# A change to a kernel

A Trainium2 kernel in raw Bass. Each change is traced through the code before it is run; then its result is given, and at the end why.

## The inputs

From the reference program:

~~~python
D_MODEL = 1024
BATCH = 1
SEQ = 256
DEPTH = 2
HEAD_DIM = 64
N_Q_HEADS = 8
N_KV_HEADS = 2
GQA_GROUP = N_Q_HEADS // N_KV_HEADS
ATTN_WIDTH = N_Q_HEADS * HEAD_DIM
KV_WIDTH = N_KV_HEADS * HEAD_DIM
QKV_COLS = ATTN_WIDTH + 2 * KV_WIDTH
CONV_WIDTH = D_MODEL - ATTN_WIDTH
IN_COLS = QKV_COLS + 3 * CONV_WIDTH
D_FF = 2752
BLOCK = 128
WINDOW = 128
N_BUCKETS = 32
MAX_DISTANCE = 128
GRID_W = 64
ROPE_THETA = 10000.0
SHORT_K = 3
HYENA_EMB = 33
HYENA_FILTER_WIDTH = 64
HYENA_MIN_DECAY = math.log(1e-2) / 0.3
HYENA_MAX_DECAY = math.log(1e-2) / 1.5
EPS = 1e-6
NEG_INF = -1e30
N_EVEN = (DEPTH + 1) // 2
N_ODD = DEPTH // 2
N_HEADS = D_MODEL // HEAD_DIM
A_HEADS = N_HEADS // 2
A_BRANCHES = ((128, 1), (512, 4), (2048, 16))
B_HEADS = N_HEADS - A_HEADS
B_Q_RANK = D_MODEL // 4
IDX_HEADS = 8
IDX_DIM = 32
TOPK_MAX = 256
C_HEADS = N_HEADS
C_KV_HEADS = C_HEADS // 8
C_WINDOW = 128
D_FF_2 = 2816
NUM_BUCKETS = 32
MAX_DISTANCE_2 = 2048
N_EVEN_2 = (DEPTH + 1) // 2
def setup_inputs(seed=0):
    out = dict(first_inputs(seed))
    for name, value in second_inputs(seed + 1).items():
        if name != "x":
            out[name + "_2"] = value
    return out
def setup_inputs(seed=0):
    import zlib
    import numpy as np
    out = dict(_drawn_inputs(seed))
    spreads = {}
    factors = {'rel_table': 2.869,
     'a_qk_g': 8.0,
     'a_sink': 8.0,
     'b_conv_b': 5.644,
     'c_qk_g': 8.0,
     'd_conv_b': 3.372,
     'd_f_b1': 3.349,
     'd_f_b2': 3.477,
     'd_f_b3': 3.146,
     'd_f_freq': 4.665,
     'final_g_2': 2.867,
     'hyb_cq_g_2': 4.24,
     'swa_sinks_2': 4.274}
    for name, (base, spread) in spreads.items():
        noise = np.random.default_rng([zlib.crc32(name.encode()), seed]).standard_normal(out[name].shape)
        drawn = base * np.exp(spread * noise) if base else spread * noise
        out[name] = __import__('jax').numpy.asarray(drawn.astype(out[name].dtype))
    for name, factor in factors.items():
        out[name] = (out[name] * factor).astype(out[name].dtype)
    return out
~~~

## The kernel

This version passes the check below. Parts that the changes do not touch are left out, as marked.

~~~python
import math
from contextlib import ExitStack
import numpy as np
import concourse.bass as bass
from concourse import mybir
F32 = mybir.dt.float32
BF16 = mybir.dt.bfloat16
ALU = mybir.AluOpType
ACT = mybir.ActivationFunctionType
AX = mybir.AxisListType
P = 128
D = 1024
KD = D // P
S = 256
TT = S // P
NFF = 22
FPAD = NFF * P
HD = 64
# ... lines 19 to 21 left out
SCALE = HD ** -0.5
# ... lines 23 to 26 left out
MODR = 4
AHEAD = 2
LAG = 2
# ... lines 30 to 47 left out
PAR_AT, PAR_W = offsets(PAR)
CST_AT, CST_W = offsets(CST)
CST0_AT, CST0_W = offsets(CST0)
STAGES = [("ffn", 66), ("ab", 26), ("ffn", 66), ("ffn", 66), ("cd", 26), ("ffn", 66),
          ("ffn", 66), ("hy", 33), ("ffn", 66), ("ffn", 66), ("sw", 18), ("ffn", 66)]
FIRST = []
# ... lines 54 to 60 left out
    cut = [len(blocks) * s // slots for s in range(slots + 1)]
    return [blocks[cut[s]:cut[s + 1]] for s in range(slots)]
MOD_AT = {0: [[]] + spread(2, 8, 20) + [[]], 2: [[]] + spread(8, 11, 20) + [[]],
# ... lines 64 to 66 left out
    if kind in ("ab", "cd"):
# ... lines 68 to 74 left out
MIXERS = {
    "ab": dict(chunks=18, values={5}, heads=attention_heads("ab")),
    "cd": dict(chunks=18, values={5}, heads=attention_heads("cd")),
    "hy": dict(chunks=23, values={8, 9, 10, 11, 18, 19, 20, 21},
# ... lines 79 to 84 stand in the diff
        def sb(name, shape, dt=F32):
            return ctx.enter_context(nc.sbuf_tensor(name, shape, dt))
        def sem(name):
            return ctx.enter_context(nc.semaphore(name))
# ... lines 89 to 91 left out
        modw = sb("modw", [P, MODR, D])
        condb = sb("condb", [P, D])
        macc = sb("macc", [P, 2, KD])
        ones = sb("ones", [P, P])
        x = sb("x", [P, KD, S])
        sq = sb("sq", [P, KD, S])
        proj = sb("proj", [P, 23, S])
# ... lines 99 to 105 left out
        biasT = sb("biasT", [P, 16, 384])
# ... lines 107 to 110 left out
        rs = sb("rs", [P, S])
        gu = sb("gu", [P, 2, 2, S])
        rsT = sb("rsT", [P, TT])
        rsI = sb("rsI", [P, TT])
        prob = sb("prob", [P, 2, TT, S])
        probT = sb("probT", [P, 2, TT * S])
        mx = sb("mx", [P, 2, TT])
        nbias = sb("nbias", [P, 2, TT])
        den = sb("den", [P, 2, TT])
# ... lines 120 to 132 stand in the diff
        zc = qb
        neg_sink = sb("neg_sink", [P, 24])
        spare = proj[:].rearrange("p c s -> p (c s)")
# ... lines 136 to 148 left out
        sqh = sq
# ... lines 150 to 153 left out
        acc = ctx.enter_context(nc.psum_tensor("acc", [P, 4 * 512], F32))
        pw = [ctx.enter_context(nc.psum_tensor(f"pw{i}", [P, 512], F32)) for i in range(LAG + 1)]
        pssq = ctx.enter_context(nc.psum_tensor("pssq", [P, 512], F32))
        def sink_col(i):
            o = PAR_AT["sinkA"][0]
            return par_s[:, o + i:o + i + 1]
        def pa(name, i=0, w=1, rows=P):
            o, _ = PAR_AT[name]
            return par_s[0:rows, o + i:o + i + w]
        def cs(name, i=0, w=None, rows=P):
            o, full = CST_AT[name]
            return cst_s[0:rows, o + i:o + i + (full if w is None else w)]
# ... lines 166 to 168 left out
        accv = acc[:].rearrange("p (k s) -> p k s", s=S)
        land_load = [sem(f"land_load{i}") for i in range(LAND)]
        hi_ready, lo_ready = sem("hi_ready"), sem("lo_ready")
        triple_used = sem("triple_used")
        mod_load = [sem(f"mod_load{i}") for i in range(MODR)]
        mod_used = sem("mod_used")
        cond_in = sem("cond_in")
        taps_out = sem("taps_out")
        sums_set = sem("sums_set")
        spectrum_ready = sem("spectrum_ready")
# ... lines 179 to 185 stand in the diff
        scaled, sum_ready, rsT_mm, rsT_ready = sem("scaled"), sem("sum_ready"), sem("rsT_mm"), sem("rsT_ready")
        sq_ready, ssq_ready = sem("sq_ready"), sem("ssq_ready")
        affine_ready, h_hi_ready, h_ready = sem("affine_ready"), sem("h_hi_ready"), sem("h_ready")
        gu_ready, silu_done, gated_ready = sem("gu_ready"), sem("silu_done"), sem("gated_ready")
        a_hi_ready, act_ready = sem("a_hi_ready"), sem("act_ready")
        x_updated, acc_done = sem("x_updated"), sem("acc_done")
        proj_mm, proj_evac = sem("proj_mm"), sem("proj_evac")
        mix_mm, mix_dve, mix_act = sem("mix_mm"), sem("mix_dve"), sem("mix_act")
        qk_ready, mask_ready = sem("qk_ready"), sem("mask_ready")
# ... lines 195 to 200 stand in the diff
        nf = np_ = nh = 0
        for i, (kind, _) in enumerate(STAGES):
            if kind == "ffn":
                ffn_no[i] = nf
                nf += 1
# ... lines 206 to 212 stand in the diff
        BIAS_IN = {"ab": 16, "hy": 48, "sw": 64}
        ROOT = {}
        for i, (kind, _) in enumerate(STAGES):
            ROOT["norm", i] = len(ROOT) + 1
            if kind == "cd":
# ... lines 218 to 223 left out
        def seen(kind, tt):
            return P if kind in ("hy", "sw") and tt == 0 else S
        block = ctx.enter_context(nc.Block())
        @block.sync
        def _(sp):
# ... lines 229 to 249 left out
            sp.dma_start(par_s[:, PAR_FIRST:PAR_W], par[:, PAR_FIRST:PAR_W]).then_inc(rest_in, 16)
            sp.dma_start(oh_s[0:33, :], cst0[0:33, 0:HOT]).then_inc(cst0_in, 16)
# ... lines 252 to 257 stand in the diff
                        load_triple(t, t % LAND)
                    if i == 0 and n == 1:
                        sp.dma_start(cst_s[:], cst).then_inc(cst_in, 16)
                    if i == 2 and n == 0:
                        sp.wait_ge(ssq_ready, 3)
                        sp.dma_start(late_s, cst0[:, HOT:CST0_W]).then_inc(decay_in, 16)
            sp.wait_ge(affine_ready, KD * (6 + 1))
            sp.dma_start(out, h).then_inc(out_saved, 16)
            sp.wait_ge(out_saved, 16)
        @block.gpsimd
# ... lines 268 to 275 stand in the diff
            pool.wait_ge(rows_saved, 64)
            for sets, before in (([(0, 0, 8)], None), ([(1, 0, 8), (2, 8, 8)], "cd"), ([(3, 0, 16)], "hy")):
                if before is not None:
                    pool.wait_ge(scores_ready, head_no[STAGE_OF[before]] + len(MIXERS[before]["heads"]))
                for which, at, count in sets:
                    pool.dma_start(biasT[:, at:at + count, :],
                                   bass.AP(scratch, which * 16 * 512, [[1, P], [512, count], [1, 384]])
                                   ).then_inc(bias_in, 16)
            pool.wait_ge(bias_in, 64)
        @block.tensor
        def _(pe):
            mm = nc.tensor.matmul
            def await_triple(t, blocks=3):
                pe.wait_ge(lo_ready, 3 * t + blocks)
            def product(o, lhs, rhs, start, stop):
                mm(o, lhs[0], rhs[0], start=start, stop=False, skip_group_check=True)
                mm(o, lhs[0], rhs[1], start=False, stop=False, skip_group_check=True)
                return mm(o, lhs[1], rhs[0], start=False, stop=stop, skip_group_check=True)
            def weights(t, b, i, j, n=P):
                return [r[:, t % RING, b, i * n + j.start:i * n + j.stop] for r in (ring_hi, ring_lo)]
            def hidden(k, j=slice(0, S)):
                return [h_hi[:, k, j], h_lo[:, k, j]]
# ... lines 298 to 327 left out
            def sumsq_of_sum(n):
                pe.wait_ge(sum_ready, n - 5)
                mm(pssq[:, 0:S], ones[:], sq[:, 0, :], start=True, stop=True).then_inc(ssq_ready, 1)
            def turn_root(n):
                pe.wait_ge(root_ready, ROOT["norm", n])
                for tt in range(TT):
                    m = mm(pssq[:, tt:tt + 1], rs[0:1, tt * P:(tt + 1) * P], ones[0:1, 0:1], start=(tt == 0), stop=True,
                           skip_group_check=True)
                m.then_inc(rsT_mm, 1)
# ... lines 337 to 427 left out
            def attention(i, kind):
# ... lines 429 to 465 left out
                def values(n):
                    qc, a, kc, vc, bias, masked, _, oc = heads[n]
# ... lines 468 to 472 left out
                    for kt in range(TT):
                        q0 = S - seen(kind, 0) if kt else 0
                        m = mm(acc[64 * a:64 * a + 64, o + q0:o + S], proj[:, vc, kt * P + 64 * a:kt * P + 64 * a + 64],
                               probT[:, g % 2, kt * S:(kt + 1) * S - q0], start=(kt == 0), stop=(kt == TT - 1),
                               skip_group_check=True)
# ... lines 478 to 485 left out
            def project_out(i, kind):
                lead = STAGES[i][1] - KD
                pe.wait_ge(o_evac, (head_no[i] + len(MIXERS[kind]["heads"])) // 2)
                for j in range(KD):
                    c = lead + j
                    t = FIRST[i] + c // 3
                    await_triple(t, c % 3 + 1)
                    for k in range(KD):
                        m = product(accv[:, j, :], weights(t, c % 3, k, slice(0, P)), hidden(k),
                                    start=(k == 0 and j % 2 == 0), stop=(k == KD - 1))
                        if k == 0 and j in (2, 4, 6):
# ... lines 497 to 502 stand in the diff
                if step == 2:
                    pe.wait_ge(spectrum_ready, 1)
# ... lines 505 to 511 stand in the diff
                pe.wait_ge(mix_dve, 4)
                for tt in range(TT):
                    for ct in range(4):
                        o = tt * 512 + ct * P
                        m = nc.tensor.transpose(acc[:, o:o + P], zc[:, ct, tt * P:(tt + 1) * P], cs("ident"))
# ... lines 517 to 520 left out
                for ct in range(4):
                    o = pw[ct // 2][:, (ct % 2) * S:(ct % 2 + 1) * S]
                    for n, (src, tab) in enumerate(((YR, "Ci"), (YN, "Si"))):
                        for jt in range(TT):
                            m = mm(o, src[:, jt, ct * P:(ct + 1) * P], cs(tab, jt * S, S),
                                   start=(n == jt == 0 and ct % 2 == 0), stop=(n == 1 and jt == TT - 1),
                                   skip_group_check=True)
                m.then_inc(mix_mm, 1)
            def indexer(i):
# ... lines 530 to 551 left out
                for r in range(4):
                    tt, hc = r // 2, r % 2
                    pe.wait_ge(mix_act, 2 + r)
                    for b in range(4):
# ... lines 556 to 562 stand in the diff
                    sumsq(i)
                if kind == "ffn":
                    ffn(i)
                    continue
# ... lines 567 to 577 stand in the diff
                    for c in range(5):
                        m = mm(accv[:, c, :], cs("rot"), proj[:, c, :], start=(c % 2 == 0), stop=True, skip_group_check=True)
# ... lines 580 to 584 left out
                project_out(i, kind)
            sumsq(NSTAGE)
# ... lines 587 to 593 stand in the diff
            def bias_rows():
                act.wait_ge(rest_in, 16)
                for which, n in enumerate((8, 8, 8, 16)):
                    act.wait_ge(filt_mm, which + 1)
                    fn(f_rows[0:n, which, :], acc[0:n, which * 512:(which + 1) * 512], ACT.Copy, scale=8.0).then_inc(rows_ready, 1)
            def filter_layer(l):
                act.wait_ge(filt_dve, l + 1)
                fn(fh(l), ft(0), ACT.Sin).then_inc(filt_act, 1)
# ... lines 602 to 607 left out
            def inverse_root(dst, src, scale, step):
                act.wait_ge(mix_mm, step)
                fn(dst, src, ACT.Ln, scale=scale, bias=eps_col[:, 0:1]).then_inc(ln_done, 1)
                inverse_roots.append(step)
                act.wait_ge(ln_done, len(inverse_roots))
                fn(dst, dst, ACT.Exp, scale=-0.5).then_inc(root_ready, 1)
# ... lines 614 to 616 left out
            def squares(n):
                for k in range(KD):
                    act.wait_ge(x_updated if n else x_in, KD * (n - 1) + k + 1 if n else 16)
                    fn(sq[:, k, :], x[:, k, :], ACT.Square).then_inc(sq_ready, 1)
            def norm_deferred(n):
                kind = STAGES[n][0]
                warm(ACT.Sqrt)
                late = STAGES[n - 1][0] == "ffn"
                if late:
# ... lines 626 to 632 stand in the diff
                        for q in (k - 1, k):
                            fn(sq[:, q, :], x[:, q, :], ACT.Square).then_inc(sq_ready, 1)
                if late:
                    split_high(AFTER[n - 1] - 1 + AHEAD, blocks=(2,))
                if kind == "ffn":
# ... lines 638 to 662 left out
            def split_high(t, blocks=range(3)):
                if t >= NT:
                    return
                act.wait_ge(land_load[t % LAND], 16 * (t // LAND + 1))
                if t >= RING:
                    act.wait_ge(triple_used, t - RING + 1)
                for b in blocks:
                    fn(ring_hi[:, t % RING, b, :], land[:, t % LAND, b, :], ACT.Copy).then_inc(hi_ready, 1)
            def silu(f, j):
                if deferred(i):
                    act.wait_ge(scaled, (f - 4) * NFF + j + 1)
                    fn(sig[:, j % 2, :], sig[:, j % 2, :], ACT.Silu).then_inc(silu_done, 1)
                else:
                    act.wait_ge(gu_ready, f * NFF + j + 1)
                    fn(sig[:, j % 2, :], pw[j % (LAG + 1)][:, 0:S], ACT.Silu).then_inc(silu_done, 1)
                act.wait_ge(gated_ready, f * NFF + j + 1)
                fn(a_hi[:, j % (LAG + 1), :], act_in[:, j % 2, :], ACT.Copy).then_inc(a_hi_ready, 1)
                if j < NFF - 1 and (j or not deferred(i)):
                    split_high(FIRST[i] + j + AHEAD)
# ... lines 682 to 693 stand in the diff
                        if i == 2 and j - 1 in LAYER_AT:
                            filter_layer(LAYER_AT.index(j - 1))
# ... lines 696 to 699 left out
                for c in range(MIXERS[kind]["chunks"]):
                    if c % 3 == 0:
                        split_high(FIRST[i] + c // 3 + AHEAD)
                    if kind == "cd" and c == 7:
                        root("filter", norm_c)
# ... lines 705 to 713 stand in the diff
                    inverse_root(rs[:], accv[:, 0, :], 1.0 / 256, 7)
                    act.wait_ge(mix_mm, 8)
                    fn(qb[:].rearrange("p c s -> p (c s)"), acc[:, 1024:2048], ACT.Copy)
                    fn(proj[:, 12:14, :].rearrange("p c s -> p (c s)"), acc[:, 0:512], ACT.Copy)
                    act.wait_ge(rsT_ready, 1)
# ... lines 719 to 728 left out
                heads = MIXERS[kind]["heads"]
                for n in range(len(heads) + 1):
                    g = head_no[i] + n
                    if n < len(heads):
# ... lines 733 to 736 left out
                        for tt in range(TT):
                            w = seen(kind, tt)
                            ins = fn(prob[:, g % 2, tt, 0:w], pw[g % 2][:, tt * S:tt * S + w], ACT.Exp, scale=SCALE,
                                     bias=nbias[:, g % 2, tt:tt + 1], accum_out=den[:, g % 2, tt:tt + 1])
# ... lines 741 to 754 left out
        def _(dve):
            v = nc.vector
            steps = [0]
            def done(ins):
                steps[0] += 1
                ins.then_inc(dve_step, 1)
                dve.wait_ge(dve_step, steps[0])
# ... lines 762 to 764 left out
            def reciprocal(dst, src, scale):
                done(v.tensor_scalar(dst, src, scale, EPS, ALU.mult, ALU.add))
                v.reciprocal(dst, dst).then_inc(recip_ready, 1)
            def sinks():
# ... lines 769 to 855 left out
            def norm(n):
# ... lines 857 to 872 left out
                for k in range(KD + 2):
# ... lines 874 to 876 left out
                    if k >= 2 and n < NSTAGE:
                        c = k - 2
                        dve.wait_ge(h_hi_ready, KD * n + c + 1)
                        if n < 6:
                            ins = v.scalar_tensor_tensor(h_lo[:, c, :], h[:, c, :], modT[:, 3 * n, c:c + 1], h_hi[:, c, :],
                                                         ALU.add, ALU.subtract)
                        else:
                            ins = v.tensor_tensor(h_lo[:, c, :], h[:, c, :], h_hi[:, c, :], ALU.subtract)
# ... lines 885 to 887 left out
            def split_low(t, blocks=range(3)):
                if t >= NT:
                    return
                for b in blocks:
                    dve.wait_ge(hi_ready, 3 * t + b + 1)
                    v.tensor_tensor(ring_lo[:, t % RING, b, :], land[:, t % LAND, b, :], ring_hi[:, t % RING, b, :],
                                    ALU.subtract).then_inc(lo_ready, 1)
            def split_output(c, n):
                done(v.tensor_copy(h_hi[:, c:c + n, :], sq[:, c:c + n, :]))
                done(v.tensor_tensor(h_lo[:, c:c + n, :], sq[:, c:c + n, :], h_hi[:, c:c + n, :], ALU.subtract))
# ... lines 898 to 922 left out
            def ffn(i):
# ... lines 924 to 951 left out
                gated(NFF - 1)
            def head_norms(i, kind, step):
# ... lines 954 to 962 stand in the diff
                for c in range(5):
                    v.tensor_tensor(sqh[:, c, :], accv[:, c, :], cs("sin"), ALU.mult)
                    ins = v.tensor_tensor(proj[:, c, :], proj[:, c, :], cs("cos"), ALU.mult)
                done(ins)
                v.tensor_tensor(proj[:, 0:5, :], proj[:, 0:5, :], sqh[:, 0:5, :], ALU.add).then_inc(qk_ready, 1)
            def short_conv(dst, src, w, b, n):
                for c in range(n):
                    ins = v.tensor_scalar(dst[:, c, :], src[:, c, :], pa(w, n + c), pa(b, c), ALU.mult, ALU.add)
                done(ins)
                for c in range(n):
                    ins = v.scalar_tensor_tensor(dst[:, c, 1:S], src[:, c, 0:S - 1], pa(w, c), dst[:, c, 1:S], ALU.mult, ALU.add)
                done(ins)
                for c in range(n):
# ... lines 976 to 987 stand in the diff
                v.tensor_tensor(zc[:], ucv[:, 4:8, :], ucv[:, 8:12, :], ALU.mult).then_inc(mix_dve, 1)
                dve.wait_ge(mix_mm, 5)
                UR = acc[:, 0:1024].rearrange("p (t c) -> p t c", t=TT)
                UI = acc[:, 1024:2048].rearrange("p (t c) -> p t c", t=TT)
# ... lines 992 to 998 left out
                for c in range(4):
                    ins = v.scalar_tensor_tensor(sq[:, 4 + c, :], zc[:, c, :], pa("skip", c),
# ... lines 1001 to 1005 left out
            def topk(i):
# ... lines 1007 to 1009 left out
                for k in range(2):
                    ins = v.scalar_tensor_tensor(sqh[:, k, :], proj[:, 12 + k, :], pa("hcq", k), rs[:], ALU.mult, ALU.mult)
# ... lines 1012 to 1015 left out
                for r in range(4):
                    tt, hc = r // 2, r % 2
                    dve.wait_ge(mix_act, 3 + r)
                    for b in range(4):
                        ins = v.scalar_tensor_tensor(msk[:, tt, :], relu[:, r % 2, b, :], widx[:, tt, 4 * hc + b:4 * hc + b + 1],
# ... lines 1021 to 1033 left out
            def attention(i, kind):
                heads = MIXERS[kind]["heads"]
# ... lines 1036 to 1061 left out
                for n in range(len(heads) + 3):
# ... lines 1063 to 1067 left out
                    if m >= 1 and m % 2 == 1 and m < len(heads):
                        g = head_no[i] + m
                        dve.wait_ge(pv_done, g + 1)
                        o = 1024 + (g // 2 % 2) * 512
# ... lines 1072 to 1077 stand in the diff
                    if (g, k) == (0, KD - 1):
                        dve.wait_ge(par_in, 16)
                    mod_block(g, k)
                    if (g, k) == (1, 3):
                        dve.wait_ge(ssq_ready, 1)
                        done(v.tensor_scalar(rs[:], pssq[:, 0:S], 1.0 / D, EPS, ALU.mult, ALU.add))
                        v.reciprocal(rs[:], rs[:]).then_inc(recip_ready, 1)
            for i, (kind, blocks) in enumerate(STAGES):
                norm(i)
                if kind == "ab":
                    sinks()
                if kind == "ffn":
# ... lines 1090 to 1095 stand in the diff
                        project_evac(i, kind)
                    for t in range(FIRST[i], FIRST[i] + (0 if deferred(i) else early)):
                        split_low(t + AHEAD)
# ... lines 1099 to 1107 stand in the diff
                        hyena(i)
                    if kind == "hy":
                        topk(i)
                    for t in range(FIRST[i] + early + AHEAD, AFTER[i]):
# ... lines 1112 to 1117 left out
def _constants():
# ... lines 1119 to 1159 left out
    seen = (d <= 128).astype(int) + (d % 4 == 0) + (d % 16 == 0)
    seen = np.where(rel > 0, 0, seen)
# ... lines 1162 to 1188 left out
        put(name, np.concatenate([a[src][0].T, a[src][0].T], axis=0))
# ... lines 1190 to 1207 left out
def _stream(a):
# ... lines 1209 to 1211 left out
    def tiles(w):
        n = w.shape[1] // P
        return w.reshape(KD, P, n, P).transpose(2, 1, 0, 3).reshape(n, P, D)
    def ffn(t, w1, w3, w2):
# ... lines 1216 to 1224 left out
    def heads(w, axis, n):
        shape = list(w.shape)
        shape[axis:axis + 1] = [n, HD]
        return np.take(w.reshape(shape), halves(n), axis=axis).reshape(w.shape)
    order = iter(((0, 0), (0, 1), (1, 0), (1, 1)))
    order2 = iter(((0, 0), (0, 1), (1, 0), (1, 1)))
    for i, (kind, _) in enumerate(STAGES):
        t = FIRST[i]
        if kind == "ffn":
            e = next(order if i < 6 else order2)
            s = "" if i < 6 else "_2"
            ffn(t, a["ffn_w1" + s][e], a["ffn_w3" + s][e], a["ffn_w2" + s][e])
            continue
# ... lines 1238 to 1244 stand in the diff
            aux = np.zeros((1, P, D), f)
            aux[0, :, 0:512] = a["hyb_wq_idx_2"][0].reshape(2, P, 256).transpose(1, 0, 2).reshape(P, 512)
            aux[0, :, 512:576] = w[:, 2848:2856].reshape(KD, P, 8).transpose(1, 0, 2).reshape(P, 64)
            parts = [tiles(np.concatenate([w[:, :2816]] + [w[:, 2816:2848]] * 4, axis=1)),
                     a["hyb_wq_b_2"][0].reshape(2, P, 512).transpose(1, 0, 2).reshape(1, P, D), aux,
# ... lines 1250 to 1256 stand in the diff
            flat[at:at + len(part)] = part
            at += len(part)
        assert at - 3 * t == STAGES[i][1]
# ... lines 1260 to 1278 left out
~~~

## The check

Each version is built for the chip and then run in the instruction-level simulator with its race detector on. The run must end, and the outputs must be finite and agree with the reference within bounds. A version can fail by a data race, a semaphore race, a deadlock, NaN or inf, wrong values, a read of memory that it has not written, or a refusal by the build. The simulator fills memory that was never written with NaN and refuses most reads of bytes that still belong to an earlier tile.

## Change 1, to the kernel above

~~~diff
--- before.py
+++ after.py
@@ -79,6 +79,14 @@
                heads=attention_heads("hyA") + attention_heads("hyB")),
     "sw": dict(chunks=10, values={9}, heads=attention_heads("sw")),
 }
+PAIRS = {
+    "ab": [(18 + c, 4, 5, (c, c + 4), (c, c + 4), c) for c in range(4)],
+    "sw": [(c, 8, 9, (c, c + 8), (8 + c, 16 + c), c) for c in range(8)],
+}
+CHUNKS = {
+    "ab": [0, 1, 2, 3, 4, 5] + [c + g for g in range(4) for c in (10, 14, 6)],
+    "sw": [8, 9] + list(range(8)),
+}
 def build(nc, stream, wmod, par, cst, cst0, xT, crow, out):
     scratch = nc.dram_tensor("bias_rows", (4, 16, 512), F32)
     with ExitStack() as ctx:
@@ -120,13 +128,20 @@
         esink = sb("esink", [P, 2, TT])
         KR = sb("KR", [P, TT, 512])
         KI = sb("KI", [P, TT, 512])
+        nb = sb("nb", [P, 2, 4])
+        dn = sb("dn", [P, 2, 4])
+        es = sb("es", [P, 2, 4])
         msk = sb("msk", [P, TT, S])
-        zeros = sb("zeros", [P, 512], BF16)
         top8 = sb("top8", [P, 2, 8])
         widx = sb("widx", [P, TT, 8])
         warmed = sb("warmed", [1, 1])
         eps_col = sb("eps_col", [P, 1])
         h = proj[:, 0:KD, :]
+        o_hi = modw[:].rearrange("p k n -> p (k n)")[:, 0:KD * P].bitcast(BF16).rearrange("p (k s) -> p k s", s=S)
+        o_lo = modw[:].rearrange("p k n -> p (k n)")[:, KD * P:2 * KD * P].bitcast(BF16).rearrange("p (k s) -> p k s", s=S)
+        pb = [prob[:], KR[:].rearrange("p t (a s) -> p t a s", a=2)]
+        def backwards(c):
+            return bass.AP(proj[:].tensor, proj[:, c, P - 1:P].offset, [[proj[:].ap[0][0], P], [P, TT], [-1, P]])
         oh_s = biasT[:].rearrange("p h c -> p (h c)")[:, 0:HOT]
         late_s = sq[:].rearrange("p k s -> p (k s)")[:, 0:CST0_W - HOT]
         wide = biasT[:].rearrange("p h c -> p (h c)")
@@ -179,7 +194,7 @@
         decay_in = sem("decay_in")
         mod_done = sem("mod_done")
         par_in, rest_in, cst_in, cst0_in, x_in = sem("par_in"), sem("rest_in"), sem("cst_in"), sem("cst0_in"), sem("x_in")
-        zeros_set = sem("zeros_set")
+        ones_set = sem("ones_set")
         cond_done = sem("cond_done")
         filt_mm, filt_dve, filt_act = sem("filt_mm"), sem("filt_dve"), sem("filt_act")
         rows_ready, rows_saved, bias_in = sem("rows_ready"), sem("rows_saved"), sem("bias_in")
@@ -195,6 +210,9 @@
         scores_ready, nb_ready, exp_done, p_ready = sem("scores_ready"), sem("nb_ready"), sem("exp_done"), sem("p_ready")
         pT_ready, ptb_ready, pv_done, o_evac = sem("pT_ready"), sem("ptb_ready"), sem("pv_done"), sem("o_evac")
         dve_step = sem("dve_step")
+        pair_s, pair_b, pair_e, pair_n = sem("pair_s"), sem("pair_b"), sem("pair_e"), sem("pair_n")
+        pair_t, pair_c, pair_v = sem("pair_t"), sem("pair_c"), sem("pair_v")
+        pair_oh, pair_o, conv_done = sem("pair_oh"), sem("pair_o"), sem("conv_done")
         recip_ready, root_ready, ln_done = sem("recip_ready"), sem("root_ready"), sem("ln_done")
         out_saved = sem("out_saved")
         ffn_no, proj_no, head_no = {}, {}, {}
@@ -206,7 +224,12 @@
             else:
                 proj_no[i], head_no[i] = np_, nh
                 np_ += MIXERS[kind]["chunks"]
-                nh += len(MIXERS[kind]["heads"])
+                nh += 0 if kind in PAIRS else len(MIXERS[kind]["heads"])
+        pair_no, n_pairs = {}, 0
+        for i, (kind, _) in enumerate(STAGES):
+            if kind in PAIRS:
+                pair_no[i] = n_pairs
+                n_pairs += len(PAIRS[kind])
         NSTAGE = len(STAGES)
         STAGE_OF = {kind: i for i, (kind, _) in enumerate(STAGES)}
         AFTER = [FIRST[i] + -(-blocks // 3) for i, (_, blocks) in enumerate(STAGES)]
@@ -252,6 +275,8 @@
             for i, (kind, blocks) in enumerate(STAGES):
                 mods = MOD_AT[i] if i in MOD_AT else []
                 for n, t in enumerate(range(FIRST[i] + AHEAD, AFTER[i] + AHEAD)):
+                    if n == 1 and i in MOD_AT and i and STAGES[i - 1][0] != "ffn":
+                        sp.wait_ge(triple_used, FIRST[i])
                     for g, k in mods[n] if n < len(mods) else []:
                         load_mod(g, k)
                     if t < NT:
@@ -268,8 +293,7 @@
         def _(pool):
             g = nc.gpsimd
             g.memset(eps_col[:], EPS)
-            g.memset(ones[:], 1.0)
-            g.memset(zeros[:], 0.0).then_inc(zeros_set, 1)
+            g.memset(ones[:], 1.0).then_inc(ones_set, 1)
             pool.wait_ge(rows_ready, 4)
             for which, n in enumerate((8, 8, 8, 16)):
                 pool.dma_start(scratch[which, 0:n, :], f_rows[0:n, which, :]).then_inc(rows_saved, 16)
@@ -497,6 +521,135 @@
                             m.then_inc(acc_done, 1)
                     if c % 3 == 2 or j == KD - 1:
                         m.then_inc(triple_used, 1)
+            def bank_of(kind, n):
+                if kind == "sw" and n < 6:
+                    return (pw[0][:], pw[1][:], acc[:, 0:512], acc[:, 512:1024], acc[:, 1024:1536], acc[:, 1536:2048])[n]
+                return (pw[0][:], pw[1][:])[n % 2]
+            def chunk(i, kind, n):
+                t, b = FIRST[i] + n // 3, n % 3
+                bank = bank_of(kind, n)
+                await_triple(t, b + 1)
+                if kind == "ab" and n >= 2:
+                    pe.wait_ge(proj_evac, proj_no[i] + n - 1)
+                if kind == "sw" and n >= 6:
+                    pe.wait_ge(proj_evac, proj_no[i] + (1, 6, 7, 8)[n - 6])
+                if CHUNKS[kind][n] in MIXERS[kind]["values"]:
+                    for tt in range(TT):
+                        for k in range(KD):
+                            m = product(bank[:, tt * P:(tt + 1) * P], hidden(k, slice(tt * P, (tt + 1) * P)),
+                                        weights(t, b, k, slice(0, P)), start=(tt == 0 and k == 0), stop=(k == KD - 1))
+                            if n and b == tt == k == 0:
+                                m.then_inc(triple_used, 1)
+                else:
+                    for k in range(KD):
+                        if n == 0:
+                            pe.wait_ge(h_ready, KD * i + k + 1)
+                        m = product(bank[:, 0:S], weights(t, b, k, slice(0, P)), hidden(k),
+                                    start=(k == 0), stop=(k == KD - 1))
+                        if n and b == k == 0:
+                            m.then_inc(triple_used, 1)
+                m.then_inc(proj_mm, 1)
+            def pair_scores(i, kind, p):
+                qc, kc, vc, bias, _, oc = PAIRS[kind][p]
+                g = pair_no[i] + p
+                if g:
+                    pe.wait_ge(pair_b, g)
+                for tt in range(TT):
+                    w = seen(kind, tt)
+                    for a in range(2):
+                        m = mm((pw[2], pssq)[a][:, tt * S:tt * S + w], proj[64 * a:64 * a + 64, qc, tt * P:(tt + 1) * P],
+                               proj[64 * a:64 * a + 64, kc, 0:w], start=(tt == 0), stop=True, skip_group_check=True)
+                m.then_inc(pair_s, 1)
+            def pair_turn(i, kind, p):
+                g = pair_no[i] + p
+                pe.wait_ge(pair_n, g + 1)
+                if g:
+                    pe.wait_ge(pair_c, g)
+                for a in range(2):
+                    for kt in range(TT):
+                        for tt in range(TT):
+                            if kt * P >= seen(kind, tt):
+                                continue
+                            o = a * 512 + kt * S + tt * P - (S - seen(kind, 0) if kt else 0)
+                            m = mm(acc[:, o:o + P], pb[g % 2][:, a, tt, kt * P:(kt + 1) * P], cs("anti"),
+                                   start=(kt == tt == 0), stop=True, skip_group_check=True)
+                m.then_inc(pair_t, 1)
+            def pair_values(i, kind, p):
+                qc, kc, vc, bias, _, oc = PAIRS[kind][p]
+                g = pair_no[i] + p
+                pe.wait_ge(pair_c, g + 1)
+                if g >= 2:
+                    pe.wait_ge(pair_o, g - 1)
+                o = 1024 + g % 2 * 512
+                for kt in range(TT):
+                    q0 = S - seen(kind, 0) if kt else 0
+                    for a in range(2):
+                        m = mm(acc[64 * a:64 * a + 64, o + q0:o + S], proj[:, vc, kt * P + 64 * a:kt * P + 64 * a + 64],
+                               probT[:, a, kt * S:(kt + 1) * S - q0], start=(kt == 0), stop=(kt == TT - 1),
+                               skip_group_check=True)
+                m.then_inc(pair_v, 1)
+            def merge(i, kind):
+                lead, last = STAGES[i][1] - KD, PAIRS[kind][-1][-1]
+                first = [k for k in range(KD) if k != last]
+                g = pair_no[i] + len(PAIRS[kind])
+                def out(j, ks):
+                    n = lead + j
+                    t, b = FIRST[i] + n // 3, n % 3
+                    await_triple(t, b + 1)
+                    for k in ks:
+                        m = product(accv[:, j, :], weights(t, b, k, slice(0, P)), [o_hi[:, k, :], o_lo[:, k, :]],
+                                    start=(k == first[0] and j % 2 == 0), stop=(k == last))
+                        if k == first[0] and j in (2, 4, 6):
+                            m.then_inc(acc_done, 1)
+                    if last in ks and (b == 2 or j == KD - 1):
+                        m.then_inc(triple_used, 1)
+                pe.wait_ge(pair_o, g - 1)
+                if kind == "ab":
+                    pe.wait_ge(conv_done, 4)
+                out(0, first)
+                out(1, first)
+                pe.wait_ge(pair_o, g)
+                out(0, [last])
+                out(1, [last])
+                for j in range(2, KD):
+                    out(j, first + [last])
+            def mixer_sw(i):
+                for n in range(6):
+                    if n == 3:
+                        sumsq_of_sum(i)
+                    chunk(i, "sw", n)
+                turn_root(i)
+                pe.wait_ge(rsT_ready, 2)
+                pe.wait_ge(bias_in, 64)
+                for p in range(10):
+                    if p < 4:
+                        chunk(i, "sw", 6 + p)
+                    if p < 8:
+                        pe.wait_ge(proj_evac, proj_no[i] + (2, 3, 4, 5, 7, 8, 9, 10)[p])
+                        pair_scores(i, "sw", p)
+                    if p >= 2:
+                        pair_values(i, "sw", p - 2)
+                    if 1 <= p <= 8:
+                        pair_turn(i, "sw", p - 1)
+                merge(i, "sw")
+            def mixer_ab(i):
+                for n in range(7):
+                    chunk(i, "ab", n)
+                head_norms(1)
+                for n in range(7, 11):
+                    chunk(i, "ab", n)
+                pe.wait_ge(qk_ready, 1)
+                pe.wait_ge(bias_in, 16)
+                for p in range(6):
+                    if p < 4:
+                        pair_scores(i, "ab", p)
+                        for n in range(11 + 2 * p, min(13 + 2 * p, 18)):
+                            chunk(i, "ab", n)
+                    if p >= 2:
+                        pair_values(i, "ab", p - 2)
+                    if 1 <= p <= 4:
+                        pair_turn(i, "ab", p - 1)
+                merge(i, "ab")
             def head_norms(step):
                 if step == 1:
                     pe.wait_ge(rows_ready, 4)
@@ -505,7 +658,7 @@
                 pe.wait_ge(mix_dve, step)
                 for c in range(5):
                     m = mm(accv[:, c, :], cs("blk"), sqh[:, c, :], start=(c % 2 == 0), stop=True, skip_group_check=True)
-                    if c == 0:
+                    if c == 0 and step == 2:
                         m.then_inc(triple_used, 1)
                 m.then_inc(mix_mm, 1)
             def long_conv():
@@ -556,7 +709,7 @@
                         m = mm(acc[:, b * 512:b * 512 + S], proj[32 * b:32 * b + 32, 12 + hc, tt * P:(tt + 1) * P],
                                proj[32 * b:32 * b + 32, 22, :], start=True, stop=True)
                     m.then_inc(mix_mm, 1)
-            pe.wait_ge(zeros_set, 1)
+            pe.wait_ge(ones_set, 1)
             sumsq(0)
             for i, (kind, blocks) in enumerate(STAGES):
                 if i and not deferred(i):
@@ -567,11 +720,14 @@
                 if kind == "ab":
                     pe.wait_ge(cst_in, 16)
                     filter_start()
+                    mixer_ab(i)
+                    continue
+                if kind == "sw":
+                    mixer_sw(i)
+                    continue
                 if kind == "cd":
                     filter_spectrum()
                 project(i, kind)
-                if kind == "ab":
-                    head_norms(1)
                 if kind == "cd":
                     head_norms(2)
                     pe.wait_ge(mix_dve, 3)
@@ -587,7 +743,7 @@
         @block.scalar
         def _(act):
             fn = nc.scalar.activation
-            act.wait_ge(zeros_set, 1)
+            act.wait_ge(ones_set, 1)
             fn(warmed[:], ones[0:1, 0:1], ACT.Silu)
             act.wait_ge(cond_in, 16)
             fn(condb[:], condb[:], ACT.Silu).then_inc(cond_done, 1)
@@ -626,7 +782,7 @@
                     split_high(AFTER[n - 1] - 1 + AHEAD, blocks=(0, 1))
                 for k in range(KD):
                     act.wait_ge(x_updated, KD * (n - 1) + k + 1)
-                    if k == 0 and STAGES[n - 1][0] != "ffn":
+                    if k == 0 and STAGES[n - 1][0] not in PAIRS and STAGES[n - 1][0] != "ffn":
                         act.wait_ge(triple_used, AFTER[n - 1])
                     fn(h_hi[:, k, :], x[:, k, :], ACT.Copy, scale=pa("ng2", (n - 6) * KD + k)).then_inc(h_hi_ready, 1)
                     if k % 2:
@@ -682,12 +838,83 @@
             squares(0)
             root(("norm", 0), rs[:])
             split_high(0)
+            def pair_exp(i, kind, p):
+                sinks, g = PAIRS[kind][p][4], pair_no[i] + p
+                act.wait_ge(pair_b, g + 1)
+                for a in range(2):
+                    for tt in range(TT):
+                        q, w = 2 * a + tt, seen(kind, tt)
+                        fn(pb[g % 2][:, a, tt, 0:w], pb[g % 2][:, a, tt, 0:w], ACT.Exp, scale=-1.0, bias=nb[:, g % 2, q:q + 1],
+                           accum_out=dn[:, g % 2, q:q + 1])
+                for a in range(2):
+                    ins = fn(es[:, g % 2, 2 * a:2 * a + 2], nb[:, g % 2, 2 * a:2 * a + 2], ACT.Exp, bias=sink_col(sinks[a]))
+                ins.then_inc(pair_e, 1)
+            def pair_copy(i, kind, p):
+                g, w = pair_no[i] + p, seen(kind, 0) + S
+                act.wait_ge(pair_t, g + 1)
+                if g:
+                    act.wait_ge(pair_v, g)
+                for a in range(2):
+                    ins = fn(probT[:, a, 0:w], acc[:, a * 512:a * 512 + w], ACT.Copy)
+                ins.then_inc(pair_c, 1)
+            def pair_out(i, kind, p):
+                g, oc = pair_no[i] + p, PAIRS[kind][p][-1]
+                act.wait_ge(pair_v, g + 1)
+                o = 1024 + g % 2 * 512
+                fn(o_hi[:, oc, :], acc[:, o:o + S], ACT.Copy).then_inc(pair_oh, 1)
+            def mixer_sw(i):
+                t = FIRST[i] + 2
+                split_high(t)
+                split_high(t + 1)
+                for p in range(11):
+                    if p >= 3:
+                        pair_out(i, "sw", p - 3)
+                    if p < 8:
+                        pair_exp(i, "sw", p)
+                    if 1 <= p <= 8:
+                        pair_copy(i, "sw", p - 1)
+                    if p in (1, 3, 5):
+                        split_high(t + 2 + p // 2)
+                split_high(t + 5)
+            def mixer_ab(i):
+                t = FIRST[i] + 2
+                def evac(n):
+                    act.wait_ge(proj_mm, proj_no[i] + n + 1)
+                    fn(proj[:, CHUNKS["ab"][n], :], pw[n % 2][:, 0:S], ACT.Copy).then_inc(proj_evac, 1)
+                for n in range(7):
+                    if n % 3 == 0:
+                        split_high(t + n // 3)
+                    evac(n)
+                inverse_root(sqh[:, 0:5, :], accv[:, 0:5, :], 1.0 / HD, 1)
+                for n in range(7, 11):
+                    evac(n)
+                    if n == 9:
+                        split_high(t + 3)
+                for p in range(7):
+                    if p < 4:
+                        for n in range(11 + 2 * p, min(13 + 2 * p, 18)):
+                            evac(n)
+                    if p >= 3:
+                        pair_out(i, "ab", p - 3)
+                    if p < 4:
+                        pair_exp(i, "ab", p)
+                    if 1 <= p <= 4:
+                        pair_copy(i, "ab", p - 1)
+                    if p < 3:
+                        split_high(t + 4 + p)
+                split_high(t + 7)
+                split_high(t + 8)
             for i, (kind, blocks) in enumerate(STAGES):
                 norm(i)
                 if i == 0:
                     split_high(1)
                 if kind == "ab":
                     bias_rows()
+                    mixer_ab(i)
+                    continue
+                if kind == "sw":
+                    mixer_sw(i)
+                    continue
                 if kind == "ffn":
                     for j in range(NFF):
                         silu(ffn_no[i], j)
@@ -705,9 +932,8 @@
                     if not deferred(i):
                         act.wait_ge(proj_mm, proj_no[i] + c + 1)
                         fn(proj[:, c, :], pw[c % 2][:, 0:S], ACT.Copy).then_inc(proj_evac, 1)
-                if kind in ("ab", "cd"):
-                    inverse_root(sqh[:, 0:5, :], accv[:, 0:5, :], 1.0 / HD, 1 if kind == "ab" else 2)
                 if kind == "cd":
+                    inverse_root(sqh[:, 0:5, :], accv[:, 0:5, :], 1.0 / HD, 2)
                     act.wait_ge(mix_mm, 4)
                     fn(ztok.rearrange("p t c -> p (t c)"), acc[:, 0:1024], ACT.Copy).then_inc(mix_act, 1)
                 if kind == "hy":
@@ -954,9 +1180,16 @@
                 dve.wait_ge(proj_evac, proj_no[i] + 5)
                 v.tensor_tensor(sqh[:, 0:5, :], proj[:, 0:5, :], proj[:, 0:5, :], ALU.mult).then_inc(mix_dve, 1)
                 r = sqh[:, 0:5, :]
+                if kind == "ab":
+                    split_low(FIRST[i] + 3)
                 dve.wait_ge(root_ready, ROOT[kind])
                 g = "aqg" if kind == "ab" else "cqg"
-                v.scalar_tensor_tensor(proj[:, 0:4, :], proj[:, 0:4, :], pa(g, 0), r[:, 0:4, :], ALU.mult, ALU.mult)
+                if kind == "ab":
+                    for c in range(4):
+                        v.scalar_tensor_tensor(backwards(18 + c), proj[:, c, :].rearrange("p (t s) -> p t s", t=TT), pa(g, 0),
+                                               r[:, c, :].rearrange("p (t s) -> p t s", t=TT), ALU.mult, ALU.mult)
+                else:
+                    v.scalar_tensor_tensor(proj[:, 0:4, :], proj[:, 0:4, :], pa(g, 0), r[:, 0:4, :], ALU.mult, ALU.mult)
                 return v.scalar_tensor_tensor(proj[:, 4, :], proj[:, 4, :], pa(g, 1), r[:, 4, :], ALU.mult, ALU.mult)
             def rope():
                 dve.wait_ge(mix_mm, 3)
@@ -976,12 +1209,6 @@
                     ins = v.scalar_tensor_tensor(dst[:, c, 0:S - 1], src[:, c, 1:S], pa(w, 2 * n + c), dst[:, c, 0:S - 1],
                                                  ALU.mult, ALU.add)
                 done(ins)
-            def gated_conv(i):
-                dve.wait_ge(proj_evac, proj_no[i] + 18)
-                done(v.tensor_tensor(zc[:], proj[:, 10:14, :], proj[:, 14:18, :], ALU.mult))
-                short_conv(sq[:, 4:8, :], zc, "bcw", "bcb", 4)
-                done(v.tensor_tensor(sq[:, 4:8, :], sq[:, 4:8, :], proj[:, 6:10, :], ALU.mult))
-                split_output(4, 4)
             def hyena(i):
                 dve.wait_ge(proj_evac, proj_no[i] + 18)
                 short_conv(ucv, proj[:, 6:18, :], "dcw", "dcb", 12)
@@ -1072,6 +1299,101 @@
                         oc = heads[m][7]
                         done(v.tensor_copy(h_hi[:, oc, :], acc[:, o:o + S]))
                         v.tensor_tensor(h_lo[:, oc, :], acc[:, o:o + S], h_hi[:, oc, :], ALU.subtract).then_inc(o_evac, 1)
+            def pair_bias(i, kind, p):
+                bias, sinks, g = PAIRS[kind][p][3], PAIRS[kind][p][4], pair_no[i] + p
+                dve.wait_ge(pair_s, g + 1)
+                if g >= 2:
+                    dve.wait_ge(pair_t, g - 1)
+                for a in range(2):
+                    for tt in range(TT):
+                        q, w = 2 * a + tt, seen(kind, tt)
+                        ins = v.tensor_tensor_reduce(pb[g % 2][:, a, tt, 0:w], (pw[2], pssq)[a][:, tt * S:tt * S + w],
+                                                     biasT[:, bias[a], (1 - tt) * P:(1 - tt) * P + w], -SCALE,
+                                                     neg_sink[:, sinks[a]:sinks[a] + 1], ALU.add, ALU.min,
+                                                     nb[:, g % 2, q:q + 1])
+                ins.then_inc(pair_b, 1)
+            def pair_normal(i, kind, p):
+                g = pair_no[i] + p
+                dve.wait_ge(pair_e, g + 1)
+                done(v.tensor_tensor(dn[:, g % 2, :], dn[:, g % 2, :], es[:, g % 2, :], ALU.add))
+                done(v.reciprocal(dn[:, g % 2, :], dn[:, g % 2, :]))
+                for a in range(2):
+                    for tt in range(TT):
+                        q, w = 2 * a + tt, seen(kind, tt)
+                        ins = v.tensor_scalar(pb[g % 2][:, a, tt, 0:w], pb[g % 2][:, a, tt, 0:w], dn[:, g % 2, q:q + 1], None, ALU.mult)
+                ins.then_inc(pair_n, 1)
+            def pair_out(i, kind, p):
+                g, oc = pair_no[i] + p, PAIRS[kind][p][-1]
+                dve.wait_ge(pair_oh, g + 1)
+                o = 1024 + g % 2 * 512
+                v.tensor_tensor(o_lo[:, oc, :], acc[:, o:o + S], o_hi[:, oc, :], ALU.subtract).then_inc(pair_o, 1)
+            def mixer_sw(i):
+                t, n0 = FIRST[i] + 2, proj_no[i]
+                def evac(n):
+                    dve.wait_ge(proj_mm, n0 + n + 1)
+                    bank = (pw[0][:], pw[1][:], acc[:, 0:512], acc[:, 512:1024], acc[:, 1024:1536], acc[:, 1536:2048])[n] if n < 6 else pw[n % 2][:]
+                    c = CHUNKS["sw"][n]
+                    if n == 1:
+                        for tt in range(TT):
+                            ins = v.tensor_scalar(proj[:, c, tt * P:(tt + 1) * P], bank[:, tt * P:(tt + 1) * P], rsT[:, tt:tt + 1],
+                                                  None, ALU.mult)
+                    elif n == 0:
+                        ins = v.tensor_tensor(proj[:, c, :], bank[:, 0:S], rs[:], ALU.mult)
+                    else:
+                        ins = v.tensor_tensor(backwards(c), bank[:, 0:S].rearrange("p (t s) -> p t s", t=TT),
+                                              rs[:].rearrange("p (t s) -> p t s", t=TT), ALU.mult)
+                    ins.then_inc(proj_evac, 1)
+                evac(0)
+                evac(2)
+                split_low(t)
+                evac(3)
+                evac(4)
+                evac(5)
+                dve.wait_ge(rsT_mm, 2)
+                v.tensor_copy(rsT[:], pssq[:, 0:TT]).then_inc(rsT_ready, 1)
+                dve.wait_ge(rsT_ready, 2)
+                evac(1)
+                for p in range(11):
+                    if 1 <= p <= 8:
+                        pair_normal(i, "sw", p - 1)
+                    if p < 4:
+                        evac(6 + p)
+                    if p in (0, 2, 4, 6):
+                        split_low(t + 1 + p // 2)
+                    if p < 8:
+                        pair_bias(i, "sw", p)
+                    if p >= 3:
+                        pair_out(i, "sw", p - 3)
+                split_low(t + 5)
+            def gate_conv(i, c):
+                z, u = zc[:, c, :], sq[:, 4 + c, :]
+                dve.wait_ge(proj_evac, proj_no[i] + 9 + 3 * c)
+                done(v.tensor_tensor(z, proj[:, 10 + c, :], proj[:, 14 + c, :], ALU.mult))
+                done(v.tensor_scalar(u, z, pa("bcw", 4 + c), pa("bcb", c), ALU.mult, ALU.add))
+                done(v.scalar_tensor_tensor(u[:, 1:S], z[:, 0:S - 1], pa("bcw", c), u[:, 1:S], ALU.mult, ALU.add))
+                done(v.scalar_tensor_tensor(u[:, 0:S - 1], z[:, 1:S], pa("bcw", 8 + c), u[:, 0:S - 1], ALU.mult, ALU.add))
+                done(v.tensor_tensor(u, u, proj[:, 6 + c, :], ALU.mult))
+                done(v.tensor_copy(o_hi[:, 4 + c, :], u))
+                v.tensor_tensor(o_lo[:, 4 + c, :], u, o_hi[:, 4 + c, :], ALU.subtract).then_inc(conv_done, 1)
+            def mixer_ab(i):
+                t = FIRST[i] + 2
+                split_low(t)
+                head_norms(i, "ab", 1).then_inc(qk_ready, 1)
+                split_low(t + 2)
+                gate_conv(i, 0)
+                split_low(t + 3)
+                for p in range(7):
+                    if 1 <= p <= 4:
+                        pair_normal(i, "ab", p - 1)
+                    if p < 4:
+                        pair_bias(i, "ab", p)
+                    if p < 3:
+                        split_low(t + 4 + p)
+                        gate_conv(i, 1 + p)
+                    if p >= 3:
+                        pair_out(i, "ab", p - 3)
+                split_low(t + 7)
+                split_low(t + 8)
             dve.wait_ge(cond_done, 1)
             for g in range(MOD0):
                 for k in range(KD):
@@ -1090,6 +1412,10 @@
                     if i == 0:
                         split_low(1)
                     ffn(i)
+                elif kind == "sw":
+                    mixer_sw(i)
+                elif kind == "ab":
+                    mixer_ab(i)
                 else:
                     early = -(-MIXERS[kind]["chunks"] // 3)
                     if deferred(i):
@@ -1099,9 +1425,6 @@
                         if kind == "cd" and t == FIRST[i]:
                             filter_norm()
                             filter_spectrum()
-                    if kind == "ab":
-                        head_norms(i, kind, 1).then_inc(qk_ready, 1)
-                        gated_conv(i)
                     if kind == "cd":
                         head_norms(i, kind, 2).then_inc(mix_dve, 1)
                         rope()
@@ -1238,7 +1561,8 @@
         if kind in ("ab", "cd"):
             l = 0 if kind == "ab" else 1
             w, wo = a["w_in"][l], a["w_out"][l]
-            parts = [tiles(np.concatenate([heads(w[:, :512], 1, 8), w[:, 512:]], axis=1)),
+            cols = tiles(np.concatenate([heads(w[:, :512], 1, 8), w[:, 512:]], axis=1))
+            parts = [cols[CHUNKS[kind]] if kind in CHUNKS else cols,
                      tiles(np.concatenate([heads(wo[:512], 0, 8), wo[512:]], axis=0))]
         elif kind == "hy":
             w = a["hyb_w_in_2"][0]
@@ -1250,7 +1574,7 @@
                      tiles(a["hyb_w_out_2"][0])]
         else:
             w = a["swa_w_in_2"][0]
-            parts = [tiles(np.concatenate([heads(w[:, :1024], 1, 16), w[:, 1024:]], axis=1)),
+            parts = [tiles(np.concatenate([heads(w[:, :1024], 1, 16), w[:, 1024:]], axis=1))[CHUNKS["sw"]],
                      tiles(heads(a["swa_w_out_2"][0], 0, 16))]
         at = 3 * t
         for part in parts:
~~~

### Trace

1. Hunks in order.
- PAIRS, CHUNKS: head pairs and the new column order for ab and sw.
- Buffers: `nb`, `dn`, `es` added, `zeros` dropped. `o_hi`, `o_lo` overlay `modw`; `pb` overlays `prob` and `KR`; `backwards` is a reversed AP into `proj`.
- Semaphores: `zeros_set` becomes `ones_set`, ten new ones are added, and `nh` skips paired kinds.
- SP: a wait on `triple_used` before later `load_mod`. Pool: one memset fewer.
- PE: `chunk`, `pair_scores`, `pair_turn`, `pair_values`, `merge` and two mixers, on banks pw0-2, pssq and acc0-3. `head_norms` increments `triple_used` only at step 2.
- ACT: norm wait skipped after paired stages; `pair_exp`, `pair_copy`, `pair_out`, mixers.
- DVE: ab head norms write `proj[18..21]`; `gated_conv` becomes `gate_conv`; pair functions and mixers.
- Host: columns permuted by CHUNKS.

2. Overlay of `modw`. It holds 4·1024 fp32 per partition. `o_hi` takes fp32 columns 0..1023, which is 2048 bf16 or 8·256; `o_lo` takes 1024..2047. Can a later modulation load overwrite them during ab? `MOD_AT[2]` begins with `[[]]`, so n=0 loads nothing, and at n=1 SP waits `triple_used >= FIRST[2]`. FIRST[2] = 22 + 9 = 31. The test is sound if 31 means that stage 1 has finished; the count is taken up in step 7.

3. Pair banks. Scores go to pw[2] and pssq, read by DVE `pair_bias`; the next scores wait `pair_b`. `pair_turn` writes acc0 and acc1 after `pair_n`, and after `pair_c` of the previous pair. ACT copies them to `probT` after `pair_t` and `pair_v`. `pair_values` alternates acc2 and acc3 and waits `pair_o >= g-1` from g=2. ACT reads that bank first, and DVE reads it only after `pair_oh`, so the two readers do not meet in one bank, which the Trainium skill calls a PSUM collision. Closed by `dve.wait_ge(pair_oh, g + 1)`.

4. Pair buffers. `pb[g%2]` is rewritten by `pair_bias` at g>=2 after `pair_t >= g-1`, so the transpose of pair g-2 has read it. `nb` and `dn` of that parity were last read by ACT before `pair_e` of g-2, which `pair_normal` awaited on DVE. `KR` serves as the odd buffer in stage 1, before `filter_spectrum` in stage 4, and in stage 10, after its use. Closed.

5. ab order. PE calls chunks 0..6, then 7..10, then p=0: 11,12; p=1: 13,14; p=2: 15,16; p=3: 17. ACT evacuates them in the same order, before `pair_exp(p)`. Does `gate_conv(0)` wait on a chunk issued too late? It needs 9 evacuations, and `CHUNKS["ab"]` puts 10, 14, 6 at n=6,7,8. For c=3 it needs 18; chunk 17 is at p=3 on PE, DVE asks only `gate_conv(i, 1+p)` at p=2, and PE reaches chunk 17 after `pair_scores` 3, which waits `pair_b >= 3`. DVE did `pair_bias(2)` before that `gate_conv`. ACT's `evac(17)` at p=3 follows `pair_copy(1)` at p=2, which needs `pair_t` 2; PE issues `pair_turn(1)` at p=2, before p=3, after `pair_n` 2, done by DVE at the start of its p=2. No cycle here.

6. `merge` for ab: `last` is 3, `first` is the other seven. Bank 0 is started at j=0 after the final `pair_values` has waited `pair_c` for all pairs; j=4..7 write acc2 and acc3 after `pair_o >= g`. `conv_done >= 4` orders the convolution halves. Data order closes.

7. `triple_used`: does ab still release nine triples? It has 18 + 8 = 26 blocks, hence `-(-26 // 3)` = 9 triples. `chunk` increments on `if n and b == k == 0`, which fires at n = 3, 6, 9, 12, 15: five increments, releasing triples 0 to 4. The value branch adds none, since it is n=5 with b=2. `merge` increments on `if last in ks and (b == 2 or j == KD - 1)`: j=2 gives n=20, b=2; j=5 gives n=23, b=2; j=7 is the end. Three increments. `out(0, ...)` is n=18, b=0, and carries no increment.

8. Triple 5 (blocks 15, 16, 17) therefore has no release in the printed code. In the passing version it was `head_norms`, whose `if c == 0:` increment came right after the 18 chunks. The change makes that `if c == 0 and step == 2`, and step 1 belongs to ab. Is the old increment perhaps a surplus? The old project_out gives three (c=20, 23, 25), and cd, with the same 18 chunks, the same 26 blocks and the same `project`, keeps its `head_norms(2)` increment. With `project` marking previous triples at block 0, as `chunk` does, 5 + 1 + 3 = 9. Its body is left out, as is `filter_start`, but neither changed. Stage 1 now gives 8.

9. The same count for sw: n = 3, 6, 9 give three; merge n=11, 14, 17 give three; six triples for 18 blocks. sw is right because its tenth chunk shares a triple with the output blocks. Only ab loses one.

10. Consequence at SP, stage 2, n=1: it waits for 31 and stage 1 ends at 30. Triples 31, 32 and 33 are already requested, as n=0 loads FIRST[2]+2. The ffn may release triple 31 and lift the count late, so this need not hang. `split_high` waits `t - RING + 1`; RING is on a left-out line, so whether it binds here stays open.

11. A wait without such slack: in `norm_deferred`, `if k == 0 and STAGES[n - 1][0] not in PAIRS and STAGES[n - 1][0] != "ffn": act.wait_ge(triple_used, AFTER[n - 1])`. For n=8 the previous stage is hy, in neither set. `silu` uses `(f - 4) * NFF` for deferred stages, and stage 8 is f=5, so stage 8 belongs to the deferred run. AFTER[7] is the exact number of triples of stages 0 to 7. With one lost, `triple_used` ends one short when PE has finished hy.

12. Can anything after hy supply it? The next releases come from stage 8's ffn, whose products need `h_hi`. ACT writes `h_hi[:, 0, :]` right behind that wait. ACT is in order and waits for PE; PE waits for `h_hi` from ACT. The cycle is closed, and nothing in Pool, SP or DVE increments `triple_used` in the printed code.

13. Remaining places. `backwards` steps dim 0 by a row and stays within chunk c (P-1 down to 0, then +P), as the Trainium skill asks of partitions. `ones_set` is incremented on the last memset and replaces the old waits. In sw, the evacuation order 0,2,3,4,5,1 fits counts (1,6,7,8) and the pair waits. Small tiles replace the 1 KiB `zeros`. No earlier fault appears; the body of the `anti` table is not printed.

14. Weighing: the missing release of ab's sixth triple holds on every schedule. It either starves a ring wait earlier, if RING is tight, or stops ACT before stage 8. It gives no wrong data first, since late release only delays overwrites. The forecast is a hang.

Verdict before the run: it deadlocks (chance of passing: 8 in 100).

### Result

The version deadlocked.

~~~text
DeadlockException: Deadlock detected!
simulate(): machine quiescent with 28 timeline(s) still parked — deadlock:
  core 0 I-18642: parked on SemWait { wait: SyncWait { sync_type: semaphore, id: 143, ant_name: Some("x_updated"), wait_mode: sem_ge_imm, wait_value: Some(15), wait_reg: None }, receive_overhead_ns: 8 }
  core 0 I-21505: parked on SemWait { wait: SyncWait { sync_type: semaphore, id: 104, ant_name: Some("triple_used"), wait_mode: sem_ge_imm, wait_value: Some(31), wait_reg: None }, receive_overhead_ns: 7 }
[cut]
~~~

## Trying a fix

Step 8's missing release of ab's triple 5 leaves `triple_used` at 30, below the printed 31. Its `x_updated` 15 is stage 2's k=6, likely fed behind 31. `merge` gets the release: the first product at j=0 follows chunk 17; sw starts with b=1.

~~~diff
--- before.py
+++ after.py
@@ -600,4 +600,6 @@
                         m = product(accv[:, j, :], weights(t, b, k, slice(0, P)), [o_hi[:, k, :], o_lo[:, k, :]],
                                     start=(k == first[0] and j % 2 == 0), stop=(k == last))
+                        if k == first[0] and j == b == 0:
+                            m.then_inc(triple_used, 1)
                         if k == first[0] and j in (2, 4, 6):
                             m.then_inc(acc_done, 1)
~~~

Stage 1 now gives 5 + 1 + 3 = 9 releases and reaches 31; sw keeps six, and no instruction gets two increments. The release follows every product on triple 5 in PE order, so it frees no slot early. The reported x update shows that the ring waits before `merge` had enough slack. The remaining risk is a second fault in the sw mixer, which the failed run never reached. Chance of passing: 85 in 100.

The patched version passed the check.

The run confirms that stage 1 lacked only this release and that sw needed none; the patched version was not run on a chip. The patch cures the fault and gives up no part of the change, though triple 5 is freed only in `merge`. A matmul of `pair_values` right after chunk 17, at p = 3, could carry the increment sooner. Which left-out wait held the x update back stays unseen.

## Why change 1 failed

The rule is one release per triple and stage, after its last reader, because the waits count releases over all stages. Before the change `head_norms` ran behind all 18 chunks and made the one for triple 5. Now it runs behind chunk 6, so narrowing it to step 2 was sound, but nothing took its place. A chip would likely hang too: the lost increment is lost on every schedule.

The trace in hindsight. Steps 7 and 8 decided it, with 5 + 3 releases against nine triples. The place of the hang was wrong. Step 10 says "this need not hang", on the idea that stage 2's ffn would release triple 31; the run stopped entering stage 2, before that ffn had all its input. Step 14's choice, an earlier ring wait or "stops ACT before stage 8", names neither place, and the wait in steps 11 and 12 was not reached. Step 4 misstates `dn`: ACT only writes it, and DVE reads it last, in `pair_normal`; `pair_n`, `pair_t` and `pair_b` order the next write behind that read. Step 8 rested partly on the unprinted body of `project`; the count of eight in the changed code comes from printed lines, but takes the left-out bodies of `sumsq` and `filter_start` to release nothing.

To carry over. When a mixer's loop is rewritten or a shared helper loses an increment, recount the releases of each stage against `-(-blocks // 3)`, above all where the last input chunk ends a triple. The first wait on the full cumulative count is where a missing release can already hang.
